# A change to a kernel

A Trainium2 kernel in Tile. Each change is traced through the code before it is run; then its result is given, and at the end why.

## The inputs

From the reference program:

~~~python
D_MODEL = 1024
BATCH = 1
SEQ = 2048
DEPTH = 1
GRID_W = 64
MIX_WIDTH = 2 * D_MODEL
HG_WIDTH = MIX_WIDTH // 2
HG_HEAD_DIM = 128
HG_HEADS = HG_WIDTH // HG_HEAD_DIM
HG_CHUNK = 32
NA_WIDTH = MIX_WIDTH - HG_WIDTH
NA_HEAD_DIM = 64
NA_HEADS = NA_WIDTH // NA_HEAD_DIM
NA_ROWS_MAX = 8
NA_KC = 16
NA_SPAN = 2 * NA_KC
IN_COLS = 5 * HG_WIDTH + 4 * NA_WIDTH
ADA_COLS = 3 * D_MODEL
DEEPNORM_ALPHA = (2 * DEPTH) ** 0.25
DEEPNORM_BETA = (8 * DEPTH) ** -0.25
LN_EPS = 1e-5
RMS_EPS = 1e-6
kernel_name = "hymba_hgrn2_natten_deepnorm_encoder"
_drawn_inputs = setup_inputs
def setup_inputs(seed: int = 0) -> dict:
    key = jax.random.key(seed)
    ks = jax.random.split(key, 12)
    f32 = jnp.float32
    x = jax.random.normal(ks[0], (BATCH, SEQ, D_MODEL), f32)
    c = jax.random.normal(ks[1], (BATCH, D_MODEL), f32)
    ada_w = jax.random.normal(ks[2], (DEPTH, D_MODEL, ADA_COLS), f32) * D_MODEL ** -0.5
    ada_b = jax.random.normal(ks[3], (DEPTH, ADA_COLS), f32) * 0.02
    w_in = jax.random.normal(ks[4], (DEPTH, D_MODEL, IN_COLS), f32) * D_MODEL ** -0.5
    lb_logits = jax.random.normal(ks[5], (2, DEPTH, HG_WIDTH), f32)
    hg_norm_g = 1.0 + 0.02 * jax.random.normal(ks[6], (DEPTH, HG_HEAD_DIM), f32)
    rpb = jax.random.normal(ks[7], (DEPTH, NA_HEADS, 2 * NA_ROWS_MAX - 1, 2 * NA_KC - 1), f32) * 0.1
    w_out = jax.random.normal(ks[8], (DEPTH, MIX_WIDTH, D_MODEL), f32) * (MIX_WIDTH ** -0.5 * DEEPNORM_BETA)
    ln_g = 1.0 + 0.02 * jax.random.normal(ks[9], (DEPTH, D_MODEL), f32)
    ln_b = 0.02 * jax.random.normal(ks[10], (DEPTH, D_MODEL), f32)
    return {"x": x, "c": c, "ada_w": ada_w, "ada_b": ada_b, "w_in": w_in, "lb_logits": lb_logits,
            "hg_norm_g": hg_norm_g, "rpb": rpb, "w_out": w_out, "ln_g": ln_g, "ln_b": ln_b}
def setup_inputs(seed=0):
    import zlib
    import numpy as np
    out = dict(_drawn_inputs(seed))
    spreads = {}
    factors = {'ada_b': 4.584, 'hg_norm_g': 68.912, 'rpb': 62.222, 'ln_g': 22.032, 'ln_b': 23.242}
    for name, (base, spread) in spreads.items():
        noise = np.random.default_rng([zlib.crc32(name.encode()), seed]).standard_normal(out[name].shape)
        drawn = base * np.exp(spread * noise) if base else spread * noise
        out[name] = __import__('jax').numpy.asarray(drawn.astype(out[name].dtype))
    for name, factor in factors.items():
        out[name] = (out[name] * factor).astype(out[name].dtype)
    return out
~~~

## The kernel

This version passes the check below. Parts that the changes do not touch are left out, as marked.

~~~python
import math
from contextlib import ExitStack, contextmanager
import concourse.bass as bass
import concourse.tile as tile
from concourse import mybir
from concourse.masks import make_identity
from concourse._compat import with_exitstack
F32 = mybir.dt.float32
F32R = mybir.dt.float32r
U32 = mybir.dt.uint32
AF = mybir.ActivationFunctionType
ALU = mybir.AluOpType
PSUM = bass.MemoryType.PSUM
D = 1024
SEQ = 2048
P = 128
KT = D // P
HALF = 1024
GRP = 512
NHEAD = 8
NPAIR = 8
GW = 64
BIG = -1.0e30
ECAP = 1.0e18
ALPHA = 2.0 ** 0.25
LN_EPS = 1e-5
PRI = 1500
RMS_EPS = 1e-6
KS = (0, 8, 24, 32)
@with_exitstack
def body(ctx: ExitStack, tc: tile.TileContext, t):
    nc = tc.nc
    dve, act, pool, pe = nc.vector, nc.scalar, nc.gpsimd, nc.tensor
    dma = nc.sync.dma_start
    x, out = t["x"], t["out"]
    cp = ctx.enter_context(tc.tile_pool(name="cp", bufs=1))
    pp = ctx.enter_context(tc.tile_pool(name="pp", bufs=2, space=PSUM))
# ... lines 38 to 49 stand in the diff
            return t[name]
# ... lines 51 to 57 stand in the diff
    sg_d = [dram(f"sgd{i}", (P, HALF)) for i in range(NHEAD)]
    nq_d = [dram(f"nq{i}", (P, 512)) for i in range(NPAIR)]
# ... lines 60 to 67 stand in the diff
        cnt[0] += 1
        f = sys._getframe(1)
        while f.f_code.co_name in ("ps", "short", "tl", "ot", "evac", "back"):
# ... lines 71 to 76 stand in the diff
    def ps(tag="mx"):
# ... lines 78 to 84 stand in the diff
    make_identity(nc, ident)
    ones = cp.tile([P, P], F32, name="ones")
    pool.memset(ones, 1.0)
    mska = cp.tile([P, P], F32, name="mska")
    dma(mska, t["mska"])
    mskd = cp.tile([P, 2, 32], F32, name="mskd")
    dma(mskd, t["mskd"])
    msks = cp.tile([P, 32], F32, name="msks")
    dma(msks, t["msks"])
    pdb = [cp.tile([P, 2 * P], F32, name=f"pdb{i}") for i in range(2)]
    for b in pdb:
        pool.memset(b, 0.0)
    pd_i = [0]
    eps_ln = cp.tile([P, 1], F32, name="eps_ln")
# ... lines 99 to 148 stand in the diff
        dve.tensor_scalar(v, var, scale, epst, op0=ALU.mult, op1=ALU.add)
        l = cp.tile([P, n], F32, tag="rs_l", name=nm("l"), bufs=4)
        act.activation(l, v, AF.Ln)
        act.activation(dst, l, AF.Exp, scale=-0.5)
        dve.tensor_mul(l, dst, dst)
        dve.tensor_mul(l, l, v)
        dve.tensor_scalar(l, l, -0.5, 1.5, op0=ALU.mult, op1=ALU.add)
        dve.tensor_mul(dst, dst, l)
    def ln_tile(src, dst):
        st = cp.tile([P, 2, 6], F32, tag="bnst", name=nm("bnst"), bufs=4)
        for i in range(2):
            dve.bn_stats(st[:, i, :], src[i])
        mv = cp.tile([P, 2], F32, tag="bnmv", name=nm("bnmv"), bufs=4)
        dve.bn_aggr(mv, st)
        r = cp.tile([P, 1], F32, tag="bnr", name=nm("bnr"), bufs=4)
        rstd_of(r, mv[:, 1:2], LN_EPS, 1.0)
        for i in range(2):
            dve.tensor_scalar(dst[i], src[i], mv[:, 0:1], r, op0=ALU.subtract, op1=ALU.mult)
    def xhat_tiles(g):
        xs = []
        for i in range(4):
            xt = [tl("x"), tl("x")]
            r0 = g * GRP + i * P
            for a in range(2):
                dma(xt[a], x[r0:r0 + P, a * 512:(a + 1) * 512])
            ln_tile(xt, xt)
# ... lines 175 to 181 stand in the diff
        act.activation(tmp, pt, AF.Identity, scale=scale1[:, k:k + 1], bias=shift[:, k:k + 1])
        dve.tensor_copy(hi, tmp)
        e_lo.tensor_tensor(lo, tmp, hi, op=ALU.subtract)
    hts = {}
    def h_alloc():
        for g in range(2):
# ... lines 188 to 219 stand in the diff
    l1m = cp.tile([P, 16], F32, name="l1m")
# ... lines 221 to 233 stand in the diff
    dma(normg, t["hg_norm_g"])
    sfb = [cp.tile([P, P], F32, name=f"sfb{u}") for u in range(NHEAD)]
    def sigmoid(e):
        dve.tensor_scalar_min(e, e, ECAP)
        act.activation(e, e, AF.Ln, bias=1.0)
        act.activation(e, e, AF.Exp, scale=-1.0)
    def rms_out(u, g, o_sb, sg, tok):
        sq = tl("t")
        act.activation(sq, o_sb, AF.Square)
        pss = ps("ss")
        pe.matmul(pss, ones, sq, start=True, stop=True)
        r = tl("t")
        act.activation(r, pss, AF.Ln, scale=1.0 / 128.0, bias=eps_rms)
        act.activation(r, r, AF.Exp, scale=-0.5)
        dve.tensor_mul(r, r, o_sb)
        yv = tl("t")
        pool.tensor_tensor(yv, r, sg, op=ALU.mult)
        dma(yT[u][:, tok:tok + 512], yv)
    def v4(tl, b):
        return tl.rearrange("p (n c) -> p n c", c=b)
    def hgrn_proj(u, half):
        st = {"e": {}, "q": [], "vt": [], "sg": []}
        for d, c0 in ((0, 2048), (1, 3072)):
            pz = proj((c0 + u * P) // P)
            with tc.high_priority(offset=PRI):
                for g in range(2):
                    e = tl("e")
                    act.activation(e, pz[g], AF.Exp, scale=-1.0)
                    st["e"][d, g] = e
        pq = proj(u)
        with tc.high_priority(offset=PRI):
            for g in range(2):
                q = tl("q")
                dve.tensor_copy(q, pq[g])
                st["q"].append(q)
        pi = proj((1024 + u * P) // P)
        with tc.high_priority(offset=PRI):
            for g in range(2):
                v = tl("vt")
                act.activation(v, pi[g], AF.Copy)
                st["vt"].append(v)
        pg = proj((4096 + u * P) // P)
        for g in range(2):
            with tc.high_priority(offset=PRI):
                gt = tl("gt")
                act.activation(gt, pg[g], AF.Copy, scale=normg[:, 0:1])
                r = tl("gt")
                act.activation(r, pg[g], AF.Exp, scale=-1.0)
            sigmoid(r)
            sg = tl("sg")
            pool.tensor_tensor(sg, gt, r, op=ALU.mult)
            st["sg"].append(sg)
        return st
    def hgrn(u, half, st):
        zs, qs, vts, sgs = st["e"], st["q"], st["vt"], st["sg"]
        S = {}
        if half == 1:
            S[0, 0] = sfb[u]
        ubs, decs, qibs, os_, vs = {}, {}, {}, {}, {}
        decb_all = tl("decb", shape=[P, 8])
        for g in range(2):
            q, vt = qs[g], vts[g]
            pv = ps("tr")
            for b in range(4):
                pe.transpose(pv[:, b * P:(b + 1) * P], vt[:, b * P:(b + 1) * P], ident)
            v = tl("v")
            act.activation(v, pv, AF.Copy)
            cs, ks = {}, {}
            for d in range(2):
                col = d * 8 + u
                e = zs[d, g]
                dve.tensor_scalar_min(e, e, ECAP)
                L = tl("g")
                act.activation(L, e, AF.Ln, bias=1.0)
# ... lines 308 to 313 left out
                for b in range(4):
                    lo, hi = b * P, (b + 1) * P
# ... lines 316 to 322 left out
            for d in range(2):
                c, k = cs[d], ks[d]
                last = 127 if d == 0 else 0
                ei = tl("ei")
                act.activation(ei, c, AF.Exp)
                dec = tl("dec", shape=[P, 4])
# ... lines 329 to 335 left out
                de = tl("de")
# ... lines 337 to 339 left out
                pk = ps("tr")
                for b in range(4):
                    pe.transpose(pk[:, b * P:(b + 1) * P], de[:, b * P:(b + 1) * P], ident)
                ke = tl("ke")
# ... lines 344 to 359 left out
                else:
                    if g == 0:
                        ub = tl("ub")
# ... lines 363 to 368 left out
            for d in range(2):
                c, k = cs[d], ks[d]
                mid = 7 if d == 0 else 8
                d0 = tl("d0")
# ... lines 373 to 378 left out
                for b in range(4):
                    for j in range(4):
                        o0 = b * P + j * 32
                        dst = pb[j * 32:(j + 1) * 32, d * P + b * 32:d * P + (b + 1) * 32]
                        pe.matmul(dst, d0[:, o0:o0 + 32], eq[:, o0:o0 + 32], start=True, stop=True, skip_group_check=True, tile_position=(0, j * 32))
            for w in (16, 32, 64):
# ... lines 385 to 397 left out
                act.activation(xq, xq, AF.Exp)
# ... lines 399 to 401 left out
                for b in range(4):
                    m = max(w, 32)
                    for j in range(P // m):
                        s0 = j * m
                        t0 = s0 if w == 16 else (j ^ 1) * m
                        pe.matmul(pa[s0:s0 + m, b * P + t0:b * P + t0 + m], xk[:, b * P + s0:b * P + s0 + m],
                                  xq[:, b * P + t0:b * P + t0 + m], start=True, stop=True, skip_group_check=True, tile_position=(0, s0))
            pm = tl("pm")
            dve.copy_predicated(v4(pm, P), mska.rearrange("p (o c) -> p o c", o=1).to_broadcast([P, 4, P]).bitcast(U32), v4(pa, P))
            pd = pdb[pd_i[0] % 2]
            pd_i[0] += 1
            for d in range(2):
                dve.copy_predicated(v4(pd[:, d * P:(d + 1) * P], 32), mskd[:, d:d + 1, :].to_broadcast([P, 4, 32]).bitcast(U32), v4(pb[:, d * P:(d + 1) * P], 32))
            ps_ = tl("pd", shape=[P, P])
            dve.tensor_tensor(ps_, pd[:, 0:P], pd[:, P:2 * P], op=ALU.add)
            for j in range(4):
                sl = slice(j * 32, (j + 1) * 32)
                dve.copy_predicated(v4(pm, P)[sl, :, sl], msks[sl].rearrange("p (o c) -> p o c", o=1).to_broadcast([32, 4, 32]).bitcast(U32), v4(ps_, 32)[sl])
            po = ps("po")
            for b in range(4):
# ... lines 422 to 425 left out
                pe.matmul(po[:, sl], v[:, sl], pm[:, sl], start=(b == 0), stop=not (has_f or has_b), skip_group_check=True)
                if has_f:
                    pe.matmul(po[:, sl], S[0, bb], qibs[0, g][:, sl], start=False, stop=not has_b, skip_group_check=True)
            os_[g] = po
        R = None
        if half == 0:
            ds_ = tl("dsuf", shape=[P, 8])
# ... lines 433 to 435 left out
        for g in (1, 0):
            po = os_[g]
            for b in range(3, -1, -1):
                sl = slice(b * P, (b + 1) * P)
                if R is not None:
                    pe.matmul(po[:, sl], R, qibs[1, g][:, sl], start=False, stop=True, skip_group_check=True)
                if half == 0 and g == 0 and b == 0:
                    break
                rn = tl("Sb", shape=[P, P])
                if R is None:
                    dve.tensor_copy(rn, ubs[g][:, sl])
                else:
                    dve.scalar_tensor_tensor(rn, R, decs[1, g][:, b:b + 1], ubs[g][:, sl], op0=ALU.mult, op1=ALU.add)
                R = rn
            ob = tl("t")
            act.activation(ob, po, AF.Copy)
            tk = slice(g * 512, (g + 1) * 512)
            if half == 0:
# ... lines 454 to 456 left out
                for b in range(4):
                    sl = slice(b * P, (b + 1) * P)
                    pool.tensor_scalar(qb[:, sl], qibs[1, g][:, sl], ds_[:, g * 4 + b:g * 4 + b + 1], 1.0, op0=ALU.mult, op1=ALU.mult)
                dma(qb_d[u][:, tk], qb)
            else:
                rms_out(u, g, ob, sgs[g], HALF + g * 512)
        if half == 1:
            for g in range(2):
                tk = slice(g * 512, (g + 1) * 512)
                qb, o1, sg = tl("cl"), tl("cl"), tl("cl")
                dma(qb, qb_d[u][:, tk])
                dma(o1, op_d[u][:, tk])
                dma(sg, sg_d[u][:, tk])
                po = ps("pc")
# ... lines 471 to 511 stand in the diff
        return bass.AP(tab.tensor, base.offset, [[64, nq], [nrow * 64, 16], [1, n * 64]])
    def load_bias(p, j, kind):
        bt = tl("bias", shape=[P, 15, 2, 32])
        bf = bt.rearrange("p a h k -> p (a h k)")
        jt = JT[j]
        if kind == "mid":
            dma(bf, table_ap(tint[p], 22, jt, 8, 0, 15))
        elif kind == "top":
            dma(bf[0:64, 0:11 * 64], table_ap(tint[p], 22, jt, 4, 4, 11))
            dma(bf[64:128, 0:8 * 64], table_ap(tedge[p], 15, jt, 4, 4, 8))
            pool.memset(bf[64:128, 8 * 64:11 * 64], BIG)
        else:
            pool.memset(bf[0:64, 0:4 * 64], BIG)
            dma(bf[0:64, 4 * 64:12 * 64], table_ap(tedge[p], 15, jt, 4, 0, 8))
            dma(bf[64:128, 0:12 * 64], table_ap(tint[p], 22, jt, 4, 4, 12))
        return bt
    pbuf, pb_i = [], [0]
    def natten_init(n):
        pbuf.clear()
        for i in range(n):
# ... lines 532 to 564 stand in the diff
            av = a.rearrange("p (j r c) -> p j r c", j=4, c=16)
            bv = b.rearrange("p (j r c) -> p j r c", j=4, c=16)
            dve.tensor_copy(av[0:64], rv[0:64])
            dve.tensor_copy(bv[64:128], rv[64:128])
# ... lines 569 to 582 stand in the diff
        def put_k(raw, n, off):
            o, i = slice(off, off + n), slice(0, n)
            dve.tensor_copy(KA[0:64, o], raw[0:64, i])
            dve.tensor_copy(KB[64:128, o], raw[64:128, i])
            act.activation(KA[64:128, o], KA[0:64, o], AF.Copy)
# ... lines 588 to 612 stand in the diff
                ws.append(w)
            for c in range(nr // 4):
                pv = ps("pt")
                for j in range(4):
# ... lines 617 to 638 stand in the diff
        (KA, KB, KL), QS, V, sgs = st["K"], st["Q"], st["V"], st["sg"]
        po = {}
        def tiles(R, j, bt):
            k0, nr = ((0, 11), (4, 15), (12, 15), (20, 12))[R]
            nk = nr * 32
            nch = (nk + P - 1) // P
            pts = []
            for hh in range(2):
                Q, K = (QS[R][hh], (KA, KB)[hh])
                qv = Q[:, j * P:(j + 1) * P]
                kr = (k0 - r_base)
                kv = K.rearrange("p (r c) -> p r c", c=GW)[:, kr:kr + nr, KS[j]:KS[j] + 32]
                lv = KL.rearrange("p (r c) -> p r c", c=GW)[:, kr:kr + nr, KS[j]:KS[j] + 32]
                hs_ = slice(hh * 64, hh * 64 + 64)
                sc = ps("sc")
                pe.matmul(sc[:, 0:nk], qv, kv, start=True, stop=False)
                pe.matmul(sc[:, 0:nk], qv[hs_], lv[hs_], start=False, stop=True)
                s = pbuf[pb_i[0] % len(pbuf)]
                pb_i[0] += 1
                mx = cp.tile([P, 3], F32, tag="mx", name=nm("mx"), bufs=6)
                dve.tensor_tensor_reduce(s[:, 0:nk].rearrange("p (r c) -> p r c", c=32), sc[:, 0:nk].rearrange("p (r c) -> p r c", c=32),
                                         bt[:, 0:nr, hh, :], scale=-0.125, scalar=3.0e38, op0=ALU.add, op1=ALU.min, accum_out=mx[:, 0:1])
                act.activation(s[:, 0:nk], s[:, 0:nk], AF.Exp, scale=-1.0, bias=mx[:, 0:1], accum_out=mx[:, 1:2])
                dve.reciprocal(mx[:, 2:3], mx[:, 1:2])
                pool.tensor_scalar(s[:, 0:nk], s[:, 0:nk], mx[:, 2:3], 1.0, op0=ALU.mult, op1=ALU.mult)
                ptp = ps("pt")
                for c in range(nch):
                    pe.transpose(ptp[:, c * P:(c + 1) * P], s[:, c * P:(c + 1) * P], ident)
                pt = tl("pt")
                if hh == 0:
                    dve.tensor_copy(pt[:, 0:nch * P], ptp[:, 0:nch * P])
                else:
                    act.activation(pt[:, 0:nch * P], ptp[:, 0:nch * P], AF.Copy)
                pts.append(pt)
            c0 = (k0 - r_base) // 4
            for c in range(nch):
                for hh in range(2):
                    hs_ = slice(hh * 64, hh * 64 + 64)
                    pe.matmul(po[R][hs_, j * P:(j + 1) * P], V[c0 + c][:, j * P + hh * 64:j * P + hh * 64 + 64], pts[hh][:, c * P:(c + 1) * P],
                              start=(c == 0), stop=(c == nch - 1), skip_group_check=True, tile_position=(0, hh * 64))
        def finish(R):
            yv = tl("yv")
            y4 = yv.rearrange("p (r j c) -> p j r c", j=4, c=16)
            o4 = po[R].rearrange("p (j r c) -> p j r c", j=4, c=16)[:, :, ::-1, :]
            s4 = sgs[R].rearrange("p (r j c) -> p j r c", j=4, c=16)
            for j in range(4):
                dve.tensor_tensor(y4[:, j], o4[:, j], s4[:, j], op=ALU.mult)
            dma(yT[8 + p][:, R * 512:(R + 1) * 512], yv)
        if half == 0:
            po[0] = ps("po")
# ... lines 689 to 691 left out
        else:
            po[1], po[2] = ps("po"), ps("po")
            for j in range(4):
                bt = load_bias(p, j, "mid")
                tiles(1, j, bt)
                tiles(2, j, bt)
            finish(1)
            finish(2)
            po[3] = ps("po")
# ... lines 701 to 731 stand in the diff
            for k in range(KT):
                a, b = short(F32R), short(F32R)
# ... lines 734 to 757 stand in the diff
        for ki, k in enumerate(KORD):
            for n in range(2):
                hi, lo = tl(f"wh{ki}_{n}", F32R), tl(f"wl{ki}_{n}", F32R)
                raw = ot("wraw", 3)
                dma(raw, t["w_out"][k * P:(k + 1) * P, n * 512:(n + 1) * 512])
                act.activation(hi, raw, AF.Copy)
                (pool if n else dve).tensor_tensor(lo, raw, hi, op=ALU.subtract)
                wo[k, n] = (hi, lo)
# ... lines 766 to 772 stand in the diff
        pzs, xts = {}, {}
# ... lines 774 to 780 stand in the diff
                q4 = KORD[qi_ * 4] // 4
                dma(yr.rearrange("p (a b) -> p a b", b=P), yq[q4][:, :, tk])
                yh, yl = ot("yh", 4, F32R), ot("yl", 4, F32R)
                act.activation(yh, yr, AF.Copy)
                pool.tensor_tensor(yl, yr, yh, op=ALU.subtract)
                for i in range(4):
                    kk = slice(i * P, (i + 1) * P)
                    f, l = (qi_ == 0 and i == 0), (qi_ == 3 and i == 3)
                    for n in range(2):
                        wh, wl = wo[q4 * 4 + i, n]
                        pe.matmul(pz[n], yh[:, kk], wh, start=f, stop=False)
                        pe.matmul(pz[n], yh[:, kk], wl, start=False, stop=False)
                        pe.matmul(pz[n], yl[:, kk], wh, start=False, stop=l)
        def out_fin(tt):
            tk = slice(tt * P, (tt + 1) * P)
            pz = pzs[tt]
# ... lines 797 to 799 left out
            for n in range(2):
                tmp = ot("tmp", 2)
                dve.tensor_tensor(tmp, pz[n], gt[n], op=ALU.mult)
                dve.scalar_tensor_tensor(xt[n], xt[n], ALPHA, tmp, op0=ALU.mult, op1=ALU.add)
            ln_tile(xt, xt)
            for n in range(2):
                pool.tensor_tensor(xt[n], xt[n], lng[n], op=ALU.mult)
                pool.tensor_tensor(xt[n], xt[n], lnb[n], op=ALU.add)
                dma(out[tk, n * 512:(n + 1) * 512], xt[n])
        for tt in range(3):
            out_part(tt, 0, 2)
        for tt in range(3):
            out_part(tt, 2, 4)
            out_fin(tt)
        for tt in range(3, 16):
            out_part(tt, 0, 4)
            out_fin(tt)
def _arrays(inp):
    import numpy as np
# ... lines 819 to 828 stand in the diff
    a["rpb"] = f["rpb"].reshape(2, 120, 31)
    a["w_out"] = f["w_out"].reshape(2 * D, D)
    a["ln_g"] = f["ln_g"].reshape(1, D)
    a["ln_b"] = f["ln_b"].reshape(1, D)
    s = np.arange(P)
    i, j = s[:, None], s[None, :]
    a["mska"] = (i // 16 != j // 16).astype(np.float32)
    i, j = s[:, None] % 32, np.arange(32)[None, :]
    same = i // 16 == j // 16
    a["mskd"] = np.stack([same & (i <= j), same & (i >= j)], 1).astype(np.float32)
    a["msks"] = same.astype(np.float32)
    return {k: np.ascontiguousarray(v) for k, v in a.items()}
def kernel(**inputs):
# ... lines 842 to 845 left out
    for name, a in _arrays(inputs).items():
        arrays[f"in_{name}"] = a
        t[name] = nc.dram_tensor(f"in_{name}", a.shape, mybir.dt.from_np(a.dtype), kind="ExternalInput").ap()
    t["out"] = nc.dram_tensor("out_0", (SEQ, D), F32, kind="ExternalOutput").ap()
# ... lines 850 to 852 left out
    return r.results[0]["out_0"].reshape(1, SEQ, D)
~~~

## The check

Each version is built for the chip and then run in the instruction-level simulator with its race detector on. The run must end, and the outputs must be finite and agree with the reference within bounds. A version can fail by a data race, a semaphore race, a deadlock, NaN or inf, wrong values, a read of memory that it has not written, or a refusal by the build. The simulator fills memory that was never written with NaN and refuses most reads of bytes that still belong to an earlier tile. Tile gives a tile its slot at its first write; tiles of one tag take their slots in the order in which the code first writes them, while other ready work may be reordered; a deadlock over slots is found when the kernel is built. The race detector takes semaphore waits and drains, with what follows from them, as order. Queue order serves between TensorE's matmuls and transposes, except in the row-tile case below; on another engine it does not order a compute instruction's write after an earlier compute instruction's read, whatever the distance. It also counts as data races, when nothing orders them, two engines on one PSUM bank and 32-partition quadrant, reads included; two matmuls from different row tiles of one tiling mode into one bank and quadrant; and two Pool instructions in which different Q7 cores both read or both write the same 16 partitions, the cores being counted from each operand's start partition. A wait on an engine's compute instruction covers its earlier compute instructions. Most reads of SBUF or PSUM bytes last written under another tensor's name are refused, padding included.

## Change 1, to the kernel above

~~~diff
--- before.py
+++ after.py
@@ -38,12 +38,17 @@
     main = ctx.enter_context(ExitStack())
     hp = main.enter_context(tc.tile_pool(name="hp", bufs=1))
     wp = main.enter_context(tc.tile_pool(name="wp", bufs=2))
+    sh = main.enter_context(tc.tile_pool(name="sh", bufs=2))
     cur = {}
     @contextmanager
-    def phase(name, bufs, psb={"mx": 6}, pmap={}):
-        with tc.tile_pool(name=name, bufs=1, reuse_waits="tile") as p, \
-                tc.tile_pool(name="p" + name, bufs=1, space=PSUM, reuse_waits="tile") as q:
-            cur.update(pool=p, bufs=bufs, psum=q, ps=psb, map=pmap, lo=pool if name[0] == "h" else dve)
+    def psum_phase(name, psb, pmap={}):
+        with tc.tile_pool(name="p" + name, bufs=1, space=PSUM, reuse_waits="tile") as q:
+            cur.update(psum=q, ps=psb, map=pmap)
+            yield
+    @contextmanager
+    def phase(name, bufs, smap={}):
+        with tc.tile_pool(name=name, bufs=1, reuse_waits="tile") as p:
+            cur.update(pool=p, bufs=bufs, smap=smap, lo=pool if name[0] == "h" else dve)
             yield
     def dram(name, shape, dt=F32):
         if name in t:
@@ -51,7 +56,7 @@
         return nc.dram_tensor(name, shape, dt, kind="Internal").ap()
     yq = [dram(f"yq{i}", (P, 4, SEQ)) for i in range(4)]
     yT = [yq[i // 4][:, i % 4, :] for i in range(16)]
-    gate_d = dram("gate_d", (P, D))
+    gate_d = dram("gate_d", (8, P))
     hs = [dram(f"hs{k}", (P, 2, HALF)) for k in range(KT)]
     op_d = [dram(f"op{i}", (P, HALF)) for i in range(NHEAD)]
     qb_d = [dram(f"qb{i}", (P, HALF)) for i in range(NHEAD)]
@@ -60,8 +65,8 @@
     nk_d = [dram(f"nk{i}", (P, 768)) for i in range(NPAIR)]
     nv_d = [dram(f"nv{i}", (P, 768)) for i in range(NPAIR)]
     ng_d = [dram(f"ng{i}", (P, 512)) for i in range(NPAIR)]
-    tedge = [dram(f"tedge{i}", (3, 16, 15, 2, 32)) for i in range(NPAIR)]
-    tint = [dram(f"tint{i}", (3, 16, 22, 2, 32)) for i in range(NPAIR)]
+    tedge = dram("tedge", (NPAIR, 3, 16, 15, 2, 32))
+    tint = dram("tint", (NPAIR, 3, 16, 22, 2, 32))
     cnt = [0]
     def nm(s):
         import sys
@@ -71,6 +76,9 @@
             f = f.f_back
         return f"{s}_{f.f_code.co_name}{f.f_lineno}_{cnt[0]}"
     def tl(tag, dt=F32, shape=None):
+        if tag in cur["smap"]:
+            tag = cur["smap"][tag]
+            return sh.tile([P, 512], dt, tag=tag, name=nm(tag), bufs=SH[tag])
         return cur["pool"].tile([P, 512] if shape is None else shape, dt, tag=tag, name=nm(tag), bufs=cur["bufs"].get(tag, 1))
     def short(dt=F32):
         return tl("s", dt)
@@ -78,7 +86,6 @@
         if tag == "pj":
             return pp.tile([P, 512], F32, tag=tag, name=nm("pj"))
         tag = cur["map"].get(tag, tag)
-        tag = tag if tag in cur["ps"] else "mx"
         return cur["psum"].tile([P, 512], F32, tag=tag, name=nm("ps"), bufs=cur["ps"][tag])
     act.preload_act_table_set("natural_log_exp_and_others")
     ident = cp.tile([P, P], F32, name="ident")
@@ -99,50 +106,29 @@
     pool.memset(eps_ln, LN_EPS)
     eps_rms = cp.tile([P, 1], F32, name="eps_rms")
     pool.memset(eps_rms, RMS_EPS)
-    c_sb = cp.tile([P, KT], F32, name="c_sb")
-    dma(c_sb, t["c"])
     adab = cp.tile([P, 24], F32, name="adab")
     dma(adab, t["ada_b"])
-    cact = cp.tile([P, KT], F32, name="cact")
-    ctmp = cp.tile([P, KT], F32, name="ctmp")
-    act.activation(ctmp, c_sb, AF.Exp, scale=-1.0)
-    dve.tensor_scalar_min(ctmp, ctmp, ECAP)
-    act.activation(ctmp, ctmp, AF.Ln, bias=1.0)
-    act.activation(ctmp, ctmp, AF.Exp, scale=-1.0)
-    dve.tensor_mul(cact, c_sb, ctmp)
     shift = cp.tile([P, KT], F32, name="shift")
     scale1 = cp.tile([P, KT], F32, name="scale1")
-    def ada_tile(j):
-        ws = []
-        for i in range(2):
-            w = tl("ada")
-            dma(w, t["ada_w"][j][:, i * 512:(i + 1) * 512])
-            ws.append(w)
-        return lambda k: ws[k // 4][:, (k % 4) * P:(k % 4 + 1) * P]
-    def modcol(m):
-        pm = ps()
-        for i, j in ((0, m), (1, 8 + m)):
-            w = ada_tile(j)
-            for k in range(KT):
-                pe.matmul(pm[:, i:i + 1], w(k), cact[:, k:k + 1], start=(k == 0), stop=(k == KT - 1))
-        dve.tensor_tensor(shift[:, m:m + 1], pm[:, 0:1], adab[:, m:m + 1], op=ALU.add)
-        dve.scalar_tensor_tensor(scale1[:, m:m + 1], pm[:, 1:2], 1.0, adab[:, 8 + m:9 + m], op0=ALU.add, op1=ALU.add)
+    gatec = cp.tile([P, KT], F32, name="gatec")
+    mod = {}
+    def mod_init():
+        c = mod["c"] = tl("cb", shape=[P, D])
+        dma(c, t["c"].to_broadcast([P, D]))
+        r = tl("ada", shape=[P, D])
+        act.activation(r, c, AF.Exp, scale=-1.0)
+        sigmoid(r)
+        dve.tensor_mul(c, c, r)
+    def modcol(j, dst, plus):
+        w = tl("ada", shape=[P, D])
+        dma(w, t["ada_w"][j])
+        s = cp.tile([P, 1], F32, tag="mods", name=nm("mods"), bufs=4)
+        dve.tensor_tensor_reduce(w, w, mod["c"], scale=1.0, scalar=0.0, op0=ALU.mult, op1=ALU.add, accum_out=s)
+        dve.scalar_tensor_tensor(dst, s, plus, adab[:, j:j + 1], op0=ALU.add, op1=ALU.add)
     def modgate():
-        gts = [short(), short()]
-        cbs = [short(), short()]
-        for i in range(2):
-            dma(gts[i], t["ada_bg"][:, i * 512:(i + 1) * 512].to_broadcast([P, 512]))
-        for k in range(KT):
-            dve.tensor_scalar_mul(cbs[k // 4][:, (k % 4) * P:(k % 4 + 1) * P], ones, cact[:, k:k + 1])
         for m in range(8):
-            w = ada_tile(16 + m)
-            pm = ps()
-            for k in range(KT):
-                pe.matmul(pm[:, 0:P], cbs[k // 4][:, (k % 4) * P:(k % 4 + 1) * P], w(k), start=(k == 0), stop=(k == KT - 1))
-            gs = gts[m // 4][:, (m % 4) * P:(m % 4 + 1) * P]
-            dve.tensor_tensor(gs, pm[:, 0:P], gs, op=ALU.add)
-        for i in range(2):
-            dma(gate_d[:, i * 512:(i + 1) * 512], gts[i])
+            modcol(16 + m, gatec[:, m:m + 1], 0.0)
+        dma(gate_d.rearrange("m p -> p m"), gatec)
     def rstd_of(dst, var, epst, scale, newton=True):
         n = dst.shape[1]
         v = cp.tile([P, n], F32, tag="rs_v", name=nm("v"), bufs=4)
@@ -175,7 +161,7 @@
             xs.append(xt)
         return xs
     def h_piece(xs, k, hi, lo, e_lo):
-        pt = ps()
+        pt = ps("pt")
         for i in range(4):
             pe.transpose(pt[:, i * P:(i + 1) * P], xs[i][k // 4][:, (k % 4) * P:(k % 4 + 1) * P], ident)
         tmp = short()
@@ -188,32 +174,35 @@
             for k in range(KT):
                 for s in range(2):
                     hts[g, k, s] = hp.tile([P, GRP], F32R, tag=f"h{g}_{k}_{s}", name=nm("h"))
-    def load_split(src, nb, dst_hi=None, dst_lo=None, e_lo=None):
+    def load_split(src, nb, alloc=None, pri=PRI):
         his, los = [], []
-        with tc.high_priority(offset=PRI):
+        with tc.high_priority(offset=pri):
             for i in range(nb):
                 raw = wp.tile([P, 512], F32, tag="wraw", name=nm("wr"))
                 dma(raw, src(i))
-                hi = wp.tile([P, 512], F32R, tag="whi", name=nm("wh"), bufs=3)
-                lo = wp.tile([P, 512], F32R, tag="wlo", name=nm("wl"), bufs=3)
+                if alloc:
+                    hi, lo = alloc("wh"), alloc("wl")
+                else:
+                    hi = wp.tile([P, 512], F32R, tag="whi", name=nm("wh"), bufs=3)
+                    lo = wp.tile([P, 512], F32R, tag="wlo", name=nm("wl"), bufs=3)
                 act.activation(hi, raw, AF.Copy)
                 cur["lo"].tensor_tensor(lo, raw, hi, op=ALU.subtract)
                 his.append(hi)
                 los.append(lo)
         return his, los
+    def proj_mm(pz, his, los, g, k):
+        wh = his[k // 4][:, (k % 4) * P:(k % 4 + 1) * P]
+        wl = los[k // 4][:, (k % 4) * P:(k % 4 + 1) * P]
+        for n, (a, b) in enumerate(((wh, hts[g, k, 0]), (wh, hts[g, k, 1]), (wl, hts[g, k, 0]))):
+            pe.matmul(pz, a, b, start=(k == 0 and n == 0), stop=(k == KT - 1 and n == 2))
     def proj(ct):
         wv = t["w_in"][ct]
         his, los = load_split(lambda i: wv[:, i * 512:(i + 1) * 512], 2)
         outs = []
         for g in range(2):
             pz = ps("pj")
-            n = 0
             for k in range(KT):
-                wh = his[k // 4][:, (k % 4) * P:(k % 4 + 1) * P]
-                wl = los[k // 4][:, (k % 4) * P:(k % 4 + 1) * P]
-                for a, b in ((wh, hts[g, k, 0]), (wh, hts[g, k, 1]), (wl, hts[g, k, 0])):
-                    pe.matmul(pz, a, b, start=(n == 0), stop=(n == 3 * KT - 1))
-                    n += 1
+                proj_mm(pz, his, los, g, k)
             outs.append(pz)
         return outs
     lbt = cp.tile([P, 16], F32, name="lbt")
@@ -221,13 +210,11 @@
     def lower_bounds():
         lg = cp.tile([P, 16], F32, name="lbl")
         dma(lg, t["lb_logits"])
-        pr = cp.tile([P, 16], F32, name="lbp")
-        dve.tensor_tensor(pr, lg, lg, op=ALU.subtract)
-        act.activation(pr, pr, AF.Exp)
-        rc = cp.tile([P, 16], F32, name="lbr")
-        dve.reciprocal(rc, pr)
-        dve.tensor_mul(pr, pr, rc)
-        dve.tensor_tensor(lbt, pr, pr, op=ALU.subtract)
+        dve.tensor_tensor(lbt, lg, lg, op=ALU.subtract)
+        act.activation(lbt, lbt, AF.Exp)
+        dve.reciprocal(lg, lbt)
+        dve.tensor_mul(lbt, lbt, lg)
+        dve.tensor_tensor(lbt, lbt, lbt, op=ALU.subtract)
         dve.tensor_scalar(l1m, lbt, -1.0, 1.0, op0=ALU.mult, op1=ALU.add)
         act.activation(l1m, l1m, AF.Ln)
     normg = cp.tile([P, 1], F32, name="normg")
@@ -471,41 +458,35 @@
                 pe.matmul(po, R, qb, start=True, stop=True)
                 dve.tensor_tensor(o1, po, o1, op=ALU.add)
                 rms_out(u, g, o1, sg, g * 512)
-    def bias_tables():
-        bigt = short()[:, 0:352]
+    def bias_fill():
+        bigt = tl("s")[:, 0:448]
         pool.memset(bigt, BIG)
-        for p in range(NPAIR):
-            flat = tint[p].rearrange("a q r h k -> (a q) (r h k)").rearrange("a (x y) -> (a x) y", y=352)
-            dma(flat[0:128, :], bigt)
-            dma(flat[128:192, :], bigt[0:64, :])
-        for hg in range(2):
-            rp = cp.tile([120, 31], F32, tag="rp", name=nm("rp"), bufs=2)
-            dma(rp, t["rpb"][hg])
-            nbs = []
-            for j in range(3):
-                nbt = short()
-                pool.memset(nbt, BIG)
-                nbs.append(nbt[0:120])
-            def put(j, i0, i1, kc0, dk, s0, ds):
-                n = i1 - i0
-                nbt = nbs[j]
-                o = i0 * 32 + kc0
-                dst = bass.AP(nbt.tensor, nbt[:, o:o + 1].offset, [list(nbt.ap[0]), [32 + dk, n], [1, 16]])
-                src = bass.AP(rp.tensor, rp[:, s0:s0 + 1].offset, [list(rp.ap[0]), [ds, n], [1, 16]])
-                dve.tensor_scalar(dst, src, 8.0, None, op0=ALU.mult)
-            put(0, 0, 9, 0, 0, 15, -1)
-            put(0, 9, 16, 1, 1, 7, 0)
-            put(1, 0, 16, 0, 1, 7, 0)
-            put(2, 0, 8, 8, 1, 7, 0)
-            put(2, 8, 16, 16, 0, 7, -1)
-            for h8 in range(8):
-                h = hg * 8 + h8
-                p, hh = h // 2, h % 2
-                for j in range(3):
-                    src = nbs[j][h8 * 15:(h8 + 1) * 15].rearrange("p (q k) -> p q k", k=32)
-                    dma(tedge[p][j].rearrange("q r h k -> r q h k")[:, :, hh, :], src)
-                    src = nbs[j][h8 * 15 + 3:h8 * 15 + 11].rearrange("p (q k) -> p q k", k=32)
-                    dma(tint[p][j].rearrange("q r h k -> r q h k")[7:15, :, hh, :], src)
+        rows = tint.rearrange("a j q r h k -> (a j q) (r h k)").rearrange("(x y) m -> y x m", y=P)
+        src = bigt.rearrange("p (o m) -> p o m", o=1).to_broadcast([P, 3, 448])
+        dma(rows[:, :, 0:448], src)
+        dma(rows[:, :, 960:1408], src)
+    def bias_tables(hg):
+        rp = cp.tile([120, 31], F32, tag="rp", name=nm("rp"))
+        dma(rp, t["rpb"][hg])
+        nbt = tl("nb", shape=[P, 1536])
+        pool.memset(nbt, BIG)
+        def put(j, i0, i1, kc0, dk, s0, ds):
+            n = i1 - i0
+            o = j * 512 + i0 * 32 + kc0
+            dst = bass.AP(nbt.tensor, nbt[:, o:o + 1].offset, [[nbt.ap[0][0], 120], [32 + dk, n], [1, 16]])
+            src = bass.AP(rp.tensor, rp[:, s0:s0 + 1].offset, [list(rp.ap[0]), [ds, n], [1, 16]])
+            dve.tensor_scalar(dst, src, 8.0, None, op0=ALU.mult)
+        put(0, 0, 9, 0, 0, 15, -1)
+        put(0, 9, 16, 1, 1, 7, 0)
+        put(1, 0, 16, 0, 1, 7, 0)
+        put(2, 0, 8, 8, 1, 7, 0)
+        put(2, 8, 16, 16, 0, 7, -1)
+        for h8 in range(8):
+            p, hh = (hg * 8 + h8) // 2, h8 % 2
+            src = nbt[h8 * 15 + 3:h8 * 15 + 11].rearrange("p (q k) -> p q k", k=32)
+            dma(tint[p].rearrange("j q r h k -> r (j q) h k")[7:15, :, hh, :], src)
+            src = nbt[h8 * 15:(h8 + 1) * 15].rearrange("p (q k) -> p q k", k=32)
+            dma(tedge[p].rearrange("j q r h k -> r (j q) h k")[:, :, hh, :], src)
     JT = (0, 1, 1, 2)
     def table_ap(tab, nrow, jt, nq, row0, n):
         base = tab[jt, 0, row0, 0, 0:1]
@@ -532,33 +513,26 @@
             b = tl("pbuf")
             pool.memset(b[:, 352:512], 0.0)
             pbuf.append(b)
-    def natten_proj(p, half):
-        r_base = 4 if half else 0
+    NCOL = (("q", 5120), ("k", 6144), ("v", 7168), ("g", 8192))
+    def evac(pt):
+        raw = tl("raw")
+        with tc.high_priority(offset=PRI):
+            act.activation(raw, pt, AF.Copy)
+        return raw
+    def natten_mm(p):
+        return {n: [evac(z) for z in proj((c + p * P) // P)] for n, c in NCOL}
+    def natten_post(p, half, raws):
         st = {"Q": {}, "V": {}, "sg": {}}
-        def evac(pt):
-            raw = tl("raw")
-            with tc.high_priority(offset=PRI):
-                act.activation(raw, pt, AF.Copy)
-            return raw
         def back(src, n0, n1):
-            raw = tl("raw")
+            raw = tl("bk")
             dma(raw[:, 0:n1 - n0], src[:, n0:n1])
             return raw
-        def gate_of(raw):
-            r = tl("raw")
-            act.activation(r, raw, AF.Exp, scale=-1.0)
-            sigmoid(r)
+        def gate_of(raw, R):
             sg = tl("sg")
-            pool.tensor_tensor(sg, raw, r, op=ALU.mult)
-            return sg
-        pg = proj((8192 + p * P) // P)
-        if half == 0:
-            st["sg"][0] = gate_of(evac(pg[0]))
-            dma(ng_d[p], evac(pg[1]))
-        else:
-            st["sg"][1] = gate_of(back(ng_d[p], 0, 512))
-            st["sg"][2] = gate_of(evac(pg[0]))
-            st["sg"][3] = gate_of(evac(pg[1]))
+            act.activation(sg, raw, AF.Exp, scale=-1.0)
+            sigmoid(sg)
+            pool.tensor_tensor(sg, raw, sg, op=ALU.mult)
+            st["sg"][R] = sg
         def put_q(raw, R):
             a, b = tl("Q", F32R), tl("Q", F32R)
             rv = raw.rearrange("p (r j c) -> p j r c", j=4, c=16)[:, :, ::-1, :]
@@ -569,14 +543,14 @@
             dve.tensor_tensor(av[64:128], rv[0:64], av[0:64], op=ALU.subtract)
             dve.tensor_tensor(bv[0:64], rv[64:128], bv[64:128], op=ALU.subtract)
             st["Q"][R] = (a, b)
-        pq = proj((5120 + p * P) // P)
+        r0, r1 = raws["q"]
         if half == 0:
-            put_q(evac(pq[0]), 0)
-            dma(nq_d[p], evac(pq[1]))
+            put_q(r0, 0)
+            dma(nq_d[p], r1)
         else:
             put_q(back(nq_d[p], 0, 512), 1)
-            put_q(evac(pq[0]), 2)
-            put_q(evac(pq[1]), 3)
+            put_q(r0, 2)
+            put_q(r1, 3)
         nt = (28 if half else 12) * GW
         KA, KB, KL = (tl(n, F32R, [P, nt]) for n in ("KA", "KB", "KL"))
         st["K"] = (KA, KB, KL)
@@ -588,25 +562,23 @@
             act.activation(KB[0:64, o], KB[64:128, o], AF.Copy)
             pool.tensor_tensor(KL[0:64, o], raw[0:64, i], KA[0:64, o], op=ALU.subtract)
             pool.tensor_tensor(KL[64:128, o], raw[64:128, i], KB[64:128, o], op=ALU.subtract)
-        pk = proj((6144 + p * P) // P)
+        r0, r1 = raws["k"]
         if half == 0:
-            r0 = evac(pk[0])
             put_k(r0, 512, 0)
             dma(nk_d[p][:, 0:256], r0[:, 256:512])
-            r1 = evac(pk[1])
             put_k(r1, 256, 512)
             dma(nk_d[p][:, 256:768], r1)
         else:
             put_k(back(nk_d[p], 0, 512), 512, 0)
             put_k(back(nk_d[p], 512, 768), 256, 512)
-            put_k(evac(pk[0]), 512, 768)
-            put_k(evac(pk[1]), 512, 1280)
+            put_k(r0, 512, 768)
+            put_k(r1, 512, 1280)
         def put_v(raw, n, chunk):
             nr = n // GW
             rv = raw[:, 0:n].rearrange("p (r c) -> p r c", c=GW)
             ws = []
             for ks_, st_ in ((0, 32), (8, 16)):
-                w = tl("vw")
+                w = tl("vw1" if ks_ else "vw0")
                 wv = w.rearrange("p (w r c) -> p w r c", w=2, c=32)[:, :, 0:nr, :]
                 src = bass.AP(rv.tensor, rv[:, 0, ks_:ks_ + 1].offset, [list(rv.ap[0]), [st_, 2], [GW, nr], [1, 32]])
                 (dve if ks_ else pool).tensor_scalar(wv, src, 1.0, 1.0, op0=ALU.mult, op1=ALU.mult)
@@ -617,22 +589,28 @@
                     w, i = ((ws[0], 0), (ws[1], 0), (ws[1], 1), (ws[0], 1))[j]
                     o = i * 256 + c * P
                     pe.transpose(pv[:, j * P:(j + 1) * P], w[:, o:o + P], ident)
-                vt = tl("V")
+                vt = tl("V2" if chunk + c > 4 else "V")
                 act.activation(vt, pv, AF.Copy)
                 st["V"][chunk + c] = vt
-        pv_ = proj((7168 + p * P) // P)
+        r0, r1 = raws["v"]
         if half == 0:
-            r0 = evac(pv_[0])
             put_v(r0, 512, 0)
             dma(nv_d[p][:, 0:256], r0[:, 256:512])
-            r1 = evac(pv_[1])
             put_v(r1, 256, 2)
             dma(nv_d[p][:, 256:768], r1)
         else:
             put_v(back(nv_d[p], 0, 512), 512, 0)
             put_v(back(nv_d[p], 512, 768), 256, 2)
-            put_v(evac(pv_[0]), 512, 3)
-            put_v(evac(pv_[1]), 512, 5)
+            put_v(r0, 512, 3)
+            put_v(r1, 512, 5)
+        r0, r1 = raws["g"]
+        if half == 0:
+            gate_of(r0, 0)
+            dma(ng_d[p], r1)
+        else:
+            gate_of(back(ng_d[p], 0, 512), 1)
+            gate_of(r0, 2)
+            gate_of(r1, 3)
         return st
     def natten(p, half, st):
         r_base = 4 if half else 0
@@ -701,31 +679,47 @@
             for j in range(4):
                 tiles(3, j, load_bias(p, j, "bot"))
             finish(3)
-    def run_units(pj, mix, half, hook=None):
-        st = pj(0, half)
-        for u in range(8):
-            nxt = None
-            mix(u, half, st)
-            if hook:
-                hook(u)
-            if u < 7:
-                nxt = pj(u + 1, half)
-            st = nxt
+    SH = {"e": 8, "q": 4, "vt": 2, "gt": 2, "sg": 4}
     HPS = ({"tr": 1, "pu": 1, "pa": 1, "pb": 1, "po": 2}, {"ss": "po", "pc": "po"})
-    NB = {"raw": 6, "sg": 6, "Q": 6, "V": 10, "vw": 3, "bias": 3, "pbuf": 6, "pt": 4, "yv": 1}
-    HB = {"e": 8, "q": 4, "vt": 2, "gt": 2, "sg": 4, "c": 4, "qi0": 1, "qi1": 3, "v": 2, "pm": 1, "ub": 1, "Sf": 6, "Sb": 5, "pd": 1, "dec": 4, "decb": 1, "dsuf": 1, "g": 4, "ei": 1, "de": 2, "ke": 1, "d0": 4, "x": 4, "t": 3, "cl": 3}
-    with phase("st", {"ada": 16, "x": 16, "s": 6}):
-        for m in range(8):
-            modcol(m)
-        h_alloc()
-        for g in range(2):
-            xs = xhat_tiles(g)
+    NPS = {"sc": 2, "pt": 2, "po": 2}
+    HB = {"c": 4, "qi0": 1, "qi1": 3, "v": 2, "pm": 1, "ub": 1, "Sf": 6, "Sb": 5, "pd": 1, "dec": 4, "decb": 1, "dsuf": 1, "g": 4, "ei": 1, "de": 2, "ke": 1, "d0": 4, "x": 4, "t": 3, "cl": 3}
+    SB_ = {"cb": 1, "ada": 4, "x": 12, "wh": 6, "wl": 6}
+    NB0 = {"V": 5, "pbuf": 5, "pt": 4, "yv": 1, "bias": 3, "x": 6, "s": 4, "nb": 1}
+    NB1 = {"V": 6, "pbuf": 6, "pt": 4, "yv": 1, "bias": 3, "Q": 6}
+    SMS = {"raw": "e", "s": "sg"}
+    SM0 = {"raw": "e", "Q": "q", "sg": "sg", "vw0": "vt", "vw1": "gt", "e": "e", "q": "q", "vt": "vt", "gt": "gt"}
+    SMH = {"e": "e", "q": "q", "vt": "vt", "gt": "gt", "sg": "sg", "raw": "e"}
+    SM1 = {"raw": "e", "sg": "sg", "vw0": "vt", "vw1": "vt", "bk": "gt", "V2": "q"}
+    def startup():
+        mod_init()
+        xs = {0: xhat_tiles(0)}
+        ws = []
+        for i, (n, c) in enumerate(NCOL):
+            if i == 2:
+                xs[1] = xhat_tiles(1)
+            wv = t["w_in"][c // P]
+            ws.append(load_split(lambda i: wv[:, i * 512:(i + 1) * 512], 2, (lambda a: tl(a, F32R)) if i else None, 0))
+        acc = {(0, 0): ps("pj"), (1, 0): ps("pj"), (2, 0): ps("sc"), (3, 0): ps("sc"), (0, 1): ps("po"), (1, 1): ps("po")}
+        for k in range(KT):
+            modcol(k, shift[:, k:k + 1], 0.0)
+            modcol(8 + k, scale1[:, k:k + 1], 1.0)
+            for g in range(2):
+                h_piece(xs[g], k, hts[g, k, 0], hts[g, k, 1], pool)
+            for (i, g), pz in acc.items():
+                proj_mm(pz, *ws[i], g, k)
+        raws = {n: [None, None] for n, _ in NCOL}
+        for i, g in ((0, 0), (1, 0), (0, 1), (1, 1), (2, 0), (3, 0)):
+            raws[NCOL[i][0]][g] = evac(acc[i, g])
+        for i in (2, 3):
+            pz = ps("pj")
             for k in range(KT):
-                h_piece(xs, k, hts[g, k, 0], hts[g, k, 1], pool if k % 2 else dve)
-        lower_bounds()
+                proj_mm(pz, *ws[i], 1, k)
+            raws[NCOL[i][0]][1] = evac(pz)
+        modgate()
+        return raws
     def n0_hook(u):
-        if u == 1:
-            modgate()
+        if u == 0:
+            bias_tables(1)
         if u in (2, 4):
             g = (u - 2) // 2
             xs = xhat_tiles(2 + g)
@@ -734,24 +728,41 @@
                 h_piece(xs, k, a, b, pool)
                 dma(hs[k][:, 0, g * GRP:(g + 1) * GRP], a.bitcast(F32))
                 dma(hs[k][:, 1, g * GRP:(g + 1) * GRP], b.bitcast(F32))
-    with phase("n0", {**NB, "x": 8, "ada": 4, "Q": 4, "V": 5, "s": 5, "pbuf": 5, "sg": 3, "raw": 6, "vw": 3}):
-        bias_tables()
-        natten_init(5)
-        run_units(natten_proj, natten, 0, n0_hook)
-    with phase("h0", HB, *HPS):
-        run_units(hgrn_proj, hgrn, 0)
+    def mixers(pj, mix, half, st, nxt, hook=None):
+        for u in range(8):
+            mix(u, half, st)
+            if hook:
+                hook(u)
+            st = pj(u + 1, half) if u < 7 else nxt()
+        return st
+    def natten_proj(p, half):
+        return natten_post(p, half, natten_mm(p))
+    h_alloc()
+    with psum_phase("n0", NPS):
+        with phase("st", SB_, SMS):
+            raws = startup()
+            lower_bounds()
+        with phase("n0", NB0, SM0):
+            bias_fill()
+            bias_tables(0)
+            natten_init(5)
+            st = mixers(natten_proj, natten, 0, natten_post(0, 0, raws), lambda: hgrn_proj(0, 0), n0_hook)
+    def half1():
         h_alloc()
         for g in range(2):
             for k in range(KT):
                 for s in range(2):
                     dma(hts[g, k, s].bitcast(F32), hs[k][:, s, g * GRP:(g + 1) * GRP])
-        run_units(hgrn_proj, hgrn, 1)
-    with phase("n1", NB, {"sc": 2, "pt": 2, "po": 2}):
+        return hgrn_proj(0, 1)
+    with psum_phase("h", *HPS), phase("h", HB, SMH):
+        st = mixers(hgrn_proj, hgrn, 0, st, half1)
+        raws = mixers(hgrn_proj, hgrn, 1, st, lambda: natten_mm(0))
+    with psum_phase("n1", NPS), phase("n1", NB1, SM1):
         natten_init(6)
-        run_units(natten_proj, natten, 1)
+        mixers(natten_proj, natten, 1, natten_post(0, 1, raws), lambda: None)
     main.close()
     KORD = [0, 1, 2, 3, 4, 5, 6, 7, 8, 9, 10, 11, 12, 13, 14, 15]
-    with phase("wo", {}) as _, tc.tile_pool(name="op", bufs=1, reuse_waits="tile") as op:
+    with psum_phase("wo", {"mx": 6}), phase("wo", {}), tc.tile_pool(name="op", bufs=1, reuse_waits="tile") as op:
         wo = {}
         def ot(tag, bufs, dt=F32):
             return op.tile([P, 512], dt, tag=tag, name=nm(tag), bufs=bufs)
@@ -766,7 +777,7 @@
         lng, lnb, gt = [], [], []
         for i in range(2):
             cs_ = slice(i * 512, (i + 1) * 512)
-            for lst, src in ((lng, t["ln_g"][:, cs_].to_broadcast([P, 512])), (lnb, t["ln_b"][:, cs_].to_broadcast([P, 512])), (gt, gate_d[:, cs_])):
+            for lst, src in ((lng, t["ln_g"][:, cs_].to_broadcast([P, 512])), (lnb, t["ln_b"][:, cs_].to_broadcast([P, 512])), (gt, gate_d.rearrange("m p -> (m p)").rearrange("(o n) -> o n", o=1)[:, cs_].to_broadcast([P, 512]))):
                 a = ot("lnc", 6)
                 dma(a, src)
                 lst.append(a)
@@ -774,7 +785,7 @@
         def out_part(tt, q0, q1):
             tk = slice(tt * P, (tt + 1) * P)
             if q0 == 0:
-                pzs[tt] = [ps(), ps()]
+                pzs[tt] = [ps("mx"), ps("mx")]
             pz = pzs[tt]
             for qi_ in range(q0, q1):
                 yr = ot("yr", 3)
@@ -819,10 +830,9 @@
     f = {k: np.asarray(v) for k, v in inp.items()}
     a = {}
     a["x"] = f["x"].reshape(SEQ, D)
-    a["c"] = f["c"].reshape(KT, P).T
-    a["ada_w"] = f["ada_w"].reshape(KT, P, 24, P).transpose(2, 1, 0, 3).reshape(24, P, D)
+    a["c"] = f["c"].reshape(1, D)
+    a["ada_w"] = f["ada_w"].reshape(D, 24, P).transpose(1, 2, 0)
     a["ada_b"] = f["ada_b"].reshape(24, P).T
-    a["ada_bg"] = f["ada_b"].reshape(1, 3 * D)[:, 2 * D:]
     a["w_in"] = f["w_in"].reshape(KT, P, 72, P).transpose(2, 1, 0, 3).reshape(72, P, D)
     a["lb_logits"] = f["lb_logits"].reshape(16, P).T
     a["hg_norm_g"] = f["hg_norm_g"].reshape(P, 1)
~~~

### Trace

1. Hunks in order.
- New SBUF pool `sh`; `phase` split into `psum_phase` and `phase` with `smap`.
- `gate_d` becomes (8, P); `tedge` and `tint` become single tensors.
- `tl` maps tags into `sh` with `SH` counts; `ps` loses the "mx" fallback.
- Modulation moves to VectorE `tensor_tensor_reduce`; new tiles `cb`, `gatec`, `mods`.
- `h_piece` uses `ps("pt")`; `load_split` gains `alloc`; `proj_mm` is factored out; `lower_bounds` works in place.
- `bias_fill` and `bias_tables(hg)` with `nbt` [P,1536].
- `natten_mm` and `natten_post` are split; new tags `bk`, `vw0/vw1`, `V2`.
- `startup`, `mixers`, new slot tables; broadcast gate load; host layouts of `c` and `ada_w`.

2. Modulation values. `ada_w` becomes [24, P, D] with `[j][p][d] = ada_w[d, j*128+p]`, and `c` is broadcast over partitions, so `s[p]` is column j*128+p of the product. `adab[:, j]` matches. `gate_d.rearrange("m p -> p m")` puts column m*128+p at flat index m*128+p, which is what the final load reads. The destination names each element once, in 4-byte descriptors, 1024 in all, far below 65,535 per engine.

3. Does every PSUM tag resolve without the fallback? Startup and natten use pj, sc, pt, po; NPS has sc, pt, po. The printed hgrn tags tr, po, ss, pc are covered by HPS. The lines allocating `pa` and `pb` are left out; HPS names both. Banks: 2 (pj) + 6 = 8. In startup, `acc` holds 2 pj, 2 sc, 2 po, leaving `pt` its 2 banks for `h_piece`. Each accumulator has a whole bank, and `start` is set at k==0, n==0.

4. Slot count of `x` in startup, 12 slots. `xhat_tiles(0)` takes 8 tiles, all held until `h_piece(xs[0], k, ...)` has read them: tiles `[i][0]` through k=3, tiles `[i][1]` through k=7. `xhat_tiles(1)` writes tiles 9 to 16 in the order [0][0], [0][1], [1][0], [1][1], [2][0], and so on. Tiles 9 to 12 get slots at once. Tile 13 waits for a g=0 tile.

5. Can g=0 reach k=3 without g=1? `h_piece` writes `pt = ps("pt")` and `tmp = short()`, which maps to tag "sg" (4 slots). Code order for both tags is k0g0, k0g1, k1g0, and so on, and tiles of one tag are first written in code order.
- `pt` of k0g1 is first written by the transpose i=0 of `xs[1][0][0]` (tile 9, present), so it takes a bank. Its transposes i=2 and i=3 need tiles 13 and 15, so the bank is held.
- k1g0 can take the bank of k0g0 once its activation has read it. The activation of k1g0 writes `tmp` of k1g0, which must follow the first write of `tmp` of k0g1.
- `act.activation(tmp, pt, AF.Identity, ...)` for k0g1 reads the whole `pt`, including the transposes of tiles 13 and 15.

6. The cycle. Tile 13 needs a free `x` slot. A slot frees only after k3g0's transposes. Tracing `pt` alone gives the same stop: bank A goes to k0g0, then k1g0; bank B is held by k0g1. Even if k1g0 were evacuated, k1g1 comes next in tag order, takes bank A with its i=0 transpose, and then waits on tile 13. Both banks are then held by g=1 pieces, so k2g0 and k3g0 never get a bank. The group-1 tiles 9 to 12 are themselves read through k=3 or k=7. No `x` slot ever frees. The passing code had `"x": 16` here and ran the groups one after the other; the change interleaves them, needing all 16 live with 12 given. The startup phase's `SB_` has `"x": 12`, and SMS does not remap it. This is a deadlock over slots on every schedule.

7. Weights in startup. i=0 uses wp `whi`/`wlo`: 2 of 3 slots each. i=1..3 use `wh`/`wl`: 6 tiles each, 6 slots. Enough.

8. Tag "e" (8 slots). Startup makes 8 `raw` tiles, all live until `natten_post(0, 0, raws)`: exactly 8. `gate_of` no longer takes a `raw`. At the n0 to h crossing, hgrn's 4 `e` tiles follow raws already consumed in `natten_post`. At the h to n1 crossing, 8 raws follow the `e` tiles of hgrn(7,1), freed by that call, and they need only pj banks.

9. Half 1 natten slots. V chunks 0..4 use "V" (5 of 6); chunks 5 and 6 use "V2", mapped to "q" (2 of 4). `vw0` and `vw1` share "vt" (2 slots), exactly the two live in one `put_v`. `bk` has 2 slots and each tile is consumed before the next pair. `sg` holds 3 of 4, and the next unit waits only on `finish` of the previous one. `Q` takes 6 of 6.

10. `x: 6` in n0 against 8 tiles from `xhat_tiles(2 + g)`. Each `h_piece` at k=0 reads `xs[0..3][0]`, which are tiles 1, 3, 5 and 7. Tile 7 needs a slot, and tiles 1 to 6 are freed only after their transposes for k up to 3 or 7. `pt` of k0 and k1 take both banks and both wait on tile 7, so k=2 never starts. This is a second slot cycle; the passing value was `"x": 8`.

11. Bias tables. A `tint` row is 22*64 = 1408 floats, and there are 8*3*16 = 384 rows = 3*128. The fill covers 0:448 (r 0..6) and 960:1408 (r 15..21); the table DMAs cover r 7..14 for both `hh`. The ranges are disjoint and complete. `bias_tables(1)` runs after unit 0, before pair 4 reads its rows. `nbt` is memset over all 1536 columns, and `put` offsets reach at most 1024 + 15*32 + 16 + 15 = 1535.

12. Space in the `h` phase cannot be totalled, since the allocation lines of several hgrn tiles are left out. The printed startup tiles come to hp 64 + wp 16 + sh 40 + st 68 = 188 KiB before `cp`, under the roughly 208 KiB usable that the Trainium skill's "SBUF — State Buffer" gives.

13. Weighing. The `x` shortage in startup (steps 4 to 6) is certain and comes first in code order; the n0 hook repeats it (step 10). Slot deadlocks are found at build, ahead of any race or value check. An earlier refusal for space or for a broadcast DMA operand is possible but is not shown by the printed lines. The forecast is a deadlock over `x` slots.

Verdict before the run: it deadlocks (chance of passing: 4 in 100).

### Result

The version deadlocked.

~~~text
DeadlockException: Deadlock detected!
Tile x_xhat_tiles156_89_305 (needed by I-307, InstDMACopy from kernel.py::159) is waiting for a slot of tag 'x' of pool 'st' (bufs=12); all of that tag's slots are held by x_xhat_tiles156_35_155, x_xhat_tiles156_36_156, x_xhat_tiles156_42_176, x_xhat_tiles156_43_177, x_xhat_tiles156_49_197, x_xhat_tiles156_50_198, x_xhat_tiles156_56_218, x_xhat_tiles156_57_219, x_xhat_tiles156_75_263, x_xhat_tiles156_76_264, x_xhat_tiles156_82_284, x_xhat_tiles156_83_285.
Tile rp_bias_tables469_273_1125 (needed by I-1126, InstDMACopy from kernel.py::470) is waiting for a slot of tag 'rp' of pool 'cp' (bufs=1); all of that tag's slots are held by rp_bias_tables469_212_869.
Tile ps_h_piece164_135_442 (needed by I-443, InstMatmult from kernel.py::166) is waiting for a slot of tag 'pt' of pool 'pn0' (bufs=2); all of that tag's slots are held by ps_h_piece164_127_396, ps_h_piece164_133_433.
Tile wh_load_split186_279_1158 (needed by I-1160, InstActivation from kernel.py::188) is waiting for a slot of tag 'whi' of pool 'wp' (bufs=3); all of that tag's slots are held by wh_load_split186_276_1152, wh_load_split186_64_241, wh_load_split186_67_247.
Tile wr_load_split181_288_1222 (needed by I-1223, InstDMACopy from kernel.py::182) is waiting for a slot of tag 'wraw' of pool 'wp' (bufs=2); all of that tag's slots are held by wr_load_split181_278_1156, wr_load_split181_285_1216.
If the tiles on a line above must be live at the same time, raise bufs= for their tag or give some of them another tag.
  line 860, in kernel: with tile.TileContext(nc, schedule_with_timeline_sim=True) as tc:
~~~

## Trying a fix

Steps 4 to 6 found it: `x_xhat_tiles156_89_305` is tile 13, the first 8 of the 12 holders are group 0, and the `pt` line shows two held `h_piece` banks. Step 10 names the same slip in `NB0`. Startup needs 16 `x` slots, n0 needs 8.

~~~diff
--- before.py
+++ after.py
@@ -684,6 +684,6 @@
     NPS = {"sc": 2, "pt": 2, "po": 2}
     HB = {"c": 4, "qi0": 1, "qi1": 3, "v": 2, "pm": 1, "ub": 1, "Sf": 6, "Sb": 5, "pd": 1, "dec": 4, "decb": 1, "dsuf": 1, "g": 4, "ei": 1, "de": 2, "ke": 1, "d0": 4, "x": 4, "t": 3, "cl": 3}
-    SB_ = {"cb": 1, "ada": 4, "x": 12, "wh": 6, "wl": 6}
-    NB0 = {"V": 5, "pbuf": 5, "pt": 4, "yv": 1, "bias": 3, "x": 6, "s": 4, "nb": 1}
+    SB_ = {"cb": 1, "ada": 4, "x": 16, "wh": 6, "wl": 6}
+    NB0 = {"V": 3, "pbuf": 5, "pt": 4, "yv": 1, "bias": 3, "x": 8, "s": 4, "nb": 1}
     NB1 = {"V": 6, "pbuf": 6, "pt": 4, "yv": 1, "bias": 3, "Q": 6}
     SMS = {"raw": "e", "s": "sg"}
~~~

Every live `x` tile then has a slot in both phases. Startup grows 8 KiB, to 196 before `cp`, whose printed tiles add about 9.5. In n0, lowering `V` from 5 to 3 pays for the two extra `x` slots; half 0 keeps only chunks 0 to 2 live, so 3 suffice. The n1 phase, untouched, totals about 207.8 KiB, close to 208. That space and a fault the deadlock hid are the remaining risks; passing is likelier than not. Chance of passing: 77 in 100.

The patched version passed the check.

The run confirms that 16 `x` slots in `SB_` and 8 in `NB0` end the deadlock and that everything fits, n1 included; the patched version was not run on a chip. The patch cures the fault and keeps the interleaved startup. It gives up two spare `V` slots, so one unit's chunks can no longer be written beside the three of the previous unit. No edit was tested alone, so the n0 shortage is counted, not proven.

## Why change 1 failed

A tag needs slots for all its tiles that must be written before the first of them can be released. Here the first release needs the transposes of k3g0, which wait through `pt` and `tmp` on k0g1. That piece reads tile 15, and `ln_tile` scales tile 15 only after it has read tile 16, so all 16 must be live. The rule that tiles of one tag are first written in code order comes from the check; here it binds `x`, `pt` and `tmp` together. Before the change, `"x": 16` and finishing group 0 before group 1 protected startup, and `"x": 8` protected the hook in n0.

On a chip. The build stops while the instructions are being ordered, so no program exists and nothing reaches a chip.

The trace in hindsight. The forecast was right. Step 6 decided it, on the counts of step 4. The `cnt` numbers in the tile names identify the pieces: the `pt` holders 127 and 133 are k0g1 and k1g0, and the waiting tile 135 is k1g1. This is the stop of step 5 and of step 6's first assignment of the banks; step 6's further case, with both banks held by group-1 pieces, was not reached. Step 10's second cycle in `n0_hook` is not reported in the message and was not run alone; the patched version has `"x": 8` and so does not have it. Steps 3, 8 and 12 rested partly on left-out lines. Step 13's doubt about an earlier refusal is settled: the deadlock came first, and the patched version, which needs more space in startup, was not refused.

To carry over. When a change interleaves the consumers of two groups of tiles of one tag, or lowers that tag's `bufs`, count the tiles that must be written under the new loop order before the first of them can be released. Tiles whose writes can wait until other ready work has released a slot need no slot of their own. Check that the first release does not wait, through another tag's write order, on a tile that has no slot yet.
